# A change to a kernel

A Trainium2 kernel in Tile for eight cores. Each change is traced through the code before it is run; then its result is given, and at the end why.

## The inputs

From the reference program:

~~~python
D_MODEL = 1024
BATCH = 1
SEQ = 1024
DEPTH = 2
GRID_W = 64
CTX_LEN = 256
N_MIXERS = 2
D_RNN = 1024
RG_HEADS = 8
RG_BLOCK = D_RNN // RG_HEADS
RG_CONV = 4
RG_C = 8.0
POOL_WINDOWS = (2, 4, 8, 16)
N_POOL_GROUPS = len(POOL_WINDOWS)
POOL_GROUP = D_MODEL // N_POOL_GROUPS
D_FF = 3 * D_MODEL
FFN_CONV = 3
N_MOD = 6
N_RG_LAYERS = (DEPTH + 1) // 2
N_POOL_LAYERS = DEPTH // 2
EPS = 1e-6
kernel_name = "hybrid_rglru_pool_dit_trunk"
_drawn_inputs = setup_float32
def setup_float32(seed: int = 0) -> dict:
    key = jax.random.key(0)
    ks = iter(jax.random.split(key, 32))
    f32 = jnp.float32
    def nrm(shape, scale):
        return jax.random.normal(next(ks), shape, f32) * scale
    a0 = jax.random.uniform(next(ks), (N_RG_LAYERS, 2, D_RNN), f32, 0.9, 0.999)
    return {
        "x": nrm((BATCH, SEQ, D_MODEL), 1.0),
        "c": nrm((BATCH, D_MODEL), 1.0),
        "ctx": nrm((BATCH, CTX_LEN, D_MODEL), 1.0),
        "c_ctx": nrm((D_MODEL,), 1.0),
        "ada_w": nrm((DEPTH, D_MODEL, N_MOD * D_MODEL), 0.5 * D_MODEL ** -0.5),
        "ada_b": nrm((DEPTH, N_MOD * D_MODEL), 0.01),
        "norm_pre_mix": 1.0 + nrm((DEPTH, D_MODEL), 0.05),
        "norm_post_mix": 1.0 + nrm((DEPTH, D_MODEL), 0.05),
        "norm_pre_ffn": 1.0 + nrm((DEPTH, D_MODEL), 0.05),
        "norm_post_ffn": 1.0 + nrm((DEPTH, D_MODEL), 0.05),
        "rg_w_in": nrm((N_RG_LAYERS, D_MODEL, 2 * D_RNN), D_MODEL ** -0.5),
        "rg_conv_w": nrm((N_RG_LAYERS, RG_CONV, D_RNN), RG_CONV ** -0.5),
        "rg_conv_b": nrm((N_RG_LAYERS, D_RNN), 0.01),
        "rg_gate_a_w": nrm((N_RG_LAYERS, 2, RG_HEADS, RG_BLOCK, RG_BLOCK), RG_BLOCK ** -0.5),
        "rg_gate_a_b": nrm((N_RG_LAYERS, 2, D_RNN), 0.01),
        "rg_gate_x_w": nrm((N_RG_LAYERS, 2, RG_HEADS, RG_BLOCK, RG_BLOCK), RG_BLOCK ** -0.5),
        "rg_gate_x_b": nrm((N_RG_LAYERS, 2, D_RNN), 0.01),
        "rg_lambda": jnp.log(a0) - jnp.log1p(-a0),
        "rg_w_out": nrm((N_RG_LAYERS, D_RNN, D_MODEL), D_RNN ** -0.5),
        "pool_w": nrm((N_POOL_LAYERS, N_POOL_GROUPS, POOL_GROUP, POOL_GROUP), POOL_GROUP ** -0.5),
        "pool_b": nrm((N_POOL_LAYERS, D_MODEL), 0.01),
        "pool_scale": 1.0 + nrm((N_POOL_LAYERS, D_MODEL), 0.1),
        "ffn_w_up": nrm((DEPTH, D_MODEL, 2 * D_FF), D_MODEL ** -0.5),
        "ffn_conv_w": nrm((DEPTH, FFN_CONV, D_FF), FFN_CONV ** -0.5),
        "ffn_conv_b": nrm((DEPTH, D_FF), 0.01),
        "ffn_w_down": nrm((DEPTH, D_FF, D_MODEL), D_FF ** -0.5),
    }
def setup_float32(seed=0):
    import zlib
    import numpy as np
    out = dict(_drawn_inputs(seed))
    spreads = {}
    factors = {'ctx': 4.244,
     'norm_post_mix': 2.679,
     'norm_post_ffn': 2.917,
     'rg_conv_b': 6.093,
     'rg_gate_a_b': 39.289,
     'rg_gate_x_b': 23.543,
     'pool_b': 8.0,
     'ffn_conv_b': 8.0}
    for name, (base, spread) in spreads.items():
        noise = np.random.default_rng([zlib.crc32(name.encode()), seed]).standard_normal(out[name].shape)
        drawn = base * np.exp(spread * noise) if base else spread * noise
        out[name] = __import__('jax').numpy.asarray(drawn.astype(out[name].dtype))
    for name, factor in factors.items():
        out[name] = (out[name] * factor).astype(out[name].dtype)
    return out
def setup_inputs():
    return {k: jnp.asarray(v).astype(jnp.bfloat16) for k, v in setup_float32(0).items()}
~~~

## The kernel

This version passes the check below. Parts that the changes do not touch are left out, as marked.

~~~python
import numpy as np
import concourse.bass as bass
import concourse.tile as tile
from concourse import mybir
from concourse.libnrt import PhysicalAddress, get_dma_mask_from_physical, logical_to_physical_core_id
F32 = mybir.dt.float32
BF = mybir.dt.bfloat16
A = mybir.ActivationFunctionType
OP = mybir.AluOpType
ET = mybir.EngineType
GROUPS = [list(range(8))]
EPS = 1e-6
RSQRT = "abs_reciprocal_sqrt_and_small"
S8 = ("core_a", "core_b", "hbm")
CUT = ((0, 24), (24, 72), (72, 128))
WINDOWS = (2, 4, 8, 16)
PIECE = ((0, 80), (80, 128))
LEAD = 128 - CUT[1][1] - 2
RUN = LEAD + CUT[0][1] - 1
def input_shard_spec():
    return {
        "x": (None, S8, None),
# ... lines 23 to 40 left out
        def band(n):
            t = np.arange(n)
            lo, hi = np.clip(t - w // 2, 0, n), np.clip(t + w // 2, 0, n)
            s = np.arange(n)[:, None]
            return ((s >= lo[None]) & (s < hi[None])).astype(np.float32), (hi - lo).astype(np.float32)
# ... lines 46 to 68 left out
def body(tc, nc, ins, out, tabs, pid, P):
    v, act, pe, gp, sp = nc.vector, nc.scalar, nc.tensor, nc.gpsimd, nc.sync
    def after(d, on):
        tc.add_manual_dep(
            d.ins, on.ins.name,
            mybir.DependencyInfo(mybir.DependencyClass.Sync, mybir.DependencyReason.DATA),
            reason="order")
        return d
    def pt(shape, dt, name, **kw):
        return P.tile(shape, dt, name=name, **kw)
    class Exchange:
        def __init__(self, outs_):
            self.outs = outs_
            self.cm = tc.collective(replica_groups=GROUPS, shared_outs=outs_, sems=len(outs_))
        def __enter__(self):
            self.cc = self.cm.__enter__()
            return self
        def __exit__(self, *a):
            return self.cm.__exit__(*a)
        def send(self, i, mine, **kw):
            n = self.cc.remote_dma_broadcast_einops(self.outs[i], mine, remote_sem=self.cc.sems[i], **kw)
            self.cc.wait_inc(self.cc.sems[i], n, acquire=[self.outs[i]])
    GATHER = dict(repeat="R p f -> S p R f")
# ... lines 92 to 110 left out
    def carve(o, shape):
        n = int(np.prod(shape[1:]))
        t = arenaC[:, o:o + n]
        return t.rearrange("p (k n) -> p k n", k=shape[1]) if len(shape) == 3 else t
# ... lines 115 to 119 left out
    gw = pt([128, 4, 128], BF, "gw")
    gp.dma_start(out=ra_[16:112, :], in_=ins["ada_b"].rearrange("l (a b) -> (l a) b", b=128))
    gp.dma_start(out=ra_[0:16, :], in_=ins["norm_pre_mix"].rearrange("l (a b) -> (l a) b", b=128))
    sp.dma_start(out=x_in[:], in_=ins["x"][0])
    sp.dma_start(out=r0[0:1, :], in_=ins["c"])
# ... lines 125 to 128 left out
    for o, n, src in (
# ... lines 130 to 134 left out
        sp.dma_start(out=rs_[o:o + n, :], in_=src)
    gp.memset(ident[:], 0.0)
    gp.affine_select(out=ident[:], in_=ident[:], compare_op=OP.not_equal, fill=1.0, base=0,
                     pattern=[[-1, 128]], channel_multiplier=1)
    v.memset(mhalf[:], -0.5)
# ... lines 140 to 164 left out
    def small(name, n=1, p=128):
        return pt([p, n], F32, name)
    def by_core(t, c):
        return t.rearrange("p (r t) -> p r t", r=8)[:, :, CUT[c][0]:CUT[c][1]]
    def cols(ps, c):
        return ps[:, 0:8 * (CUT[c][1] - CUT[c][0])]
    def cols_r(ps, c):
        return cols(ps, c).rearrange("p (r i) -> p r i", r=8)
    def halves(t):
        return [t[:, 0:512], t[:, 512:1024]]
    def adab(l, o, n):
        return parA[:, 16 + 48 * l + o:16 + 48 * l + o + n]
    def mcols(l, j):
        return mod0[:, 8 * j:8 * j + 8, 0] if l == 0 else mod1[:, 8 * j:8 * j + 8]
    def pool_rstd(parts, n, name):
        m = small(name + "_m", p=n)
        v.tensor_scalar(m[:], parts[0], parts[1], EPS, OP.add, OP.add)
        r = small(name + "_r", p=n)
        gp.tensor_tensor(r[:], m[:], mhalf[0:n, :], OP.pow)
        return r
    def prefetch(func):
        act.activation(junk[:], epsc[:], func)
    def warm(n, ps, on=None):
        for i in range(n):
            m = pe.matmul(ps[:, 0:512], lhsT=ones_s[:], rhs=wz[:], start=True, stop=True)
            if i == 0 and on is not None:
                after(m, on)
# ... lines 192 to 204 left out
        def spread(h, ps_of):
            ps[h] = ps_of(f"{name}_p{h}")
            for i in range(2):
                pe.matmul(ps[h][:], lhsT=ones_s[:], rhs=d[:, i, 4 * h:4 * h + 4, :], start=(i == 0), stop=(i == 1))
        def finish(h):
            act.copy(row[:, 512 * h:512 * h + 512], ps[h][:])
        return row, spread, finish
    def load_up(l, gate):
        wv = ins["ffn_w_up"][l].rearrange("(k p) n -> p k n", p=128)
        for j in range(2):
            for q in range(2):
                d = sp.dma_start(out=wup[l][:, 4 * q:4 * q + 4, 384 * j:384 * j + 384],
                                 in_=wv[:, 4 * q:4 * q + 4, bass.ds(pid * 384 + 3072 * j, 384)])
                after(d, gate)
    def down_pieces(l):
        wv = ins["ffn_w_down"][l].rearrange("(r m p) n -> m p r n", r=8, m=3)
        ts = [pt([128, 8, 1024], BF, f"wd{l}{m}", tag=f"wd{m}") for m in range(3)]
        todo = [(m, q) for m in range(3) for q in range(4)]
        def load(n, gate):
            for _ in range(min(n, len(todo))):
                m, q = todo.pop(0)
                after(sp.dma_start(out=ts[m][:, 2 * q:2 * q + 2, :], in_=wv[m][:, 2 * q:2 * q + 2, :]), gate)
        return ts, load
    def shift_col(l):
        sh = pt([128, 8], BF, f"shf{l}")
        gp.tensor_copy(sh[:], mcols(l, 3))
        return sh
    def up_bias(l, sh, ps):
        for m in range(6):
            for k in range(8):
                pe.matmul(ps[:, m:m + 1], lhsT=wup[l][:, k, 128 * m:128 * m + 128], rhs=sh[:, k:k + 1],
                          start=(k == 0), stop=(k == 7))
        b = small(f"upb{l}", 6)
        return b, lambda eng: (eng.copy if eng is act else eng.tensor_copy)(b[:], ps[:, 0:6])
    def up_fold(l):
        af = small(f"af{l}", 8)
        v.scalar_tensor_tensor(af[:], mcols(l, 4), 1.0, parB[:, 16 + 8 * l:24 + 8 * l], OP.add, OP.mult)
        def fold(ks, eng):
            for k in ks:
                w = wup[l][:, k, :]
                if eng is act:
                    act.activation(w, w, A.Copy, scale=af[:, k:k + 1])
                else:
                    v.tensor_scalar(w, w, af[:, k:k + 1], None, OP.mult)
        return fold
    with tc.sbuf_pool(name="rg", bufs=1) as B, tc.psum_pool(name="smps", bufs=2) as SM:
        def bt(shape, dt, name, **kw):
            return B.tile(shape, dt, name=name, **kw)
        def sm(shape, dt, name):
            return SM.tile(shape, dt, name=name, tag="sm")
# ... lines 255 to 262 left out
        s0 = [small(f"x0s{h}") for h in range(2)]
        act.activation(sq[:], x_in[:, 0:512], A.Square, scale=1.0 / 32.0, accum_out=s0[0][:])
        sqd = bt([128, 512], BF, "sqd")
        v.scalar_tensor_tensor(sqd[:], x_in[:, 512:1024], 1.0 / 1024.0, x_in[:, 512:1024], OP.mult, OP.mult,
                               accum_out=s0[1][:])
        act.activation(th0[:], p0[:], A.Tanh, scale=0.5)
        prefetch(A.Softplus)
# ... lines 270 to 274 left out
        Z = zpool.__enter__()
        def zt(name, n=512, tag=None):
            return Z.tile([128, 512], F32, name=name, tag=tag or name)[:, 0:n]
# ... lines 278 to 287 left out
        for h in range(2):
            act.activation((sq, sqb)[h][0:32, :], ctx_in[:, 512 * h:512 * h + 512], A.Square, scale=1.0 / 32.0,
                           accum_out=sc0[h][:])
        ex.send(0, mA[:], **GATHER)
        for c in (0, 2, 1):
# ... lines 293 to 321 left out
        for s in range(2):
            gp.tensor_copy(shb[:, s], mod0[:, 0:8, s])
        for k in range(8):
            v.tensor_scalar(wlr[:, k, :], winr[:, k, :], acol[:, 0, k:k + 1], None, OP.mult)
# ... lines 326 to 332 left out
        def z_mm(c):
            for k in range(8):
                z = pe.matmul(cols(rec[c], c), lhsT=wlr[:, k, :], rhs=xall[c][:, :, k, :],
                              start=(k == 0), stop=(k == 7))
            return z
        def z_out(c):
            act.activation(by_core(rlv, c), cols_r(rec[c], c), A.Identity, bias=zb[:, 0:1])
# ... lines 340 to 371 left out
        after(sp.dma_start(out=wing, in_=wiv[:, :, bass.ds(pid * 128, 128)]), z)
        after(sp.dma_start(out=adaB, in_=ins["ada_w"][0, :, 2048:6144]), z)
# ... lines 374 to 383 left out
        def runs(t, at, last):
            w = t[:, at:at + 9 * 128].rearrange("p (j i) -> p j i", i=128)
            return w[:, 0:8, RUN:128] if last else w[:, :, 0:RUN]
        UB = 256 - LEAD
        sa = [bt([128, 1280], BF, f"sa{k}", tag=tg)[:, 0:5 * RUN].rearrange("p (j i) -> p j i", i=RUN)
              for k, tg in enumerate(("w0", "m0", "w1", "m1"))]
        VJ = 5
        def tap(k):
            return runs(rl, k, False)[:, 0:VJ]
# ... lines 393 to 408 left out
        v.tensor_scalar(ub[:, 0:256], cvc[:], cb, None, OP.add)
        gp.tensor_copy(ub[:, 1280:1536], ub[:, 0:256])
        v.tensor_scalar(cl[:], spl[:], 4.0, None, OP.mult)
        v.tensor_scalar(cln[:], spl[:], -4.0, None, OP.mult)
# ... lines 413 to 417 left out
        PS = gpool.__enter__()
        def gate_tile(d, which):
            return PS.tile([128, 1536], F32, name=f"gt{d}{which}", tag="big")
        def gate_runs(ps, d, last):
            o, i = runs(ps, 256 - 256 * d, last), runs(ub, UB, last)
            n = 8 if last else 9
            edges = [e for e in ((0, 2, 6, n) if d == 0 else (0, 4, 8, 9)) if e <= n]
            for a, b in zip(edges, edges[1:]):
                pe.matmul(o[:, a:b], lhsT=gw[:, 2 * d, :], rhs=i[:, a:b], start=True, stop=True)
        def gate_mm(d, which):
            ps = gate_tile(d, which)
            base = 0 if d == 0 else 256
            cuts = (LEAD, 512, 1024, LEAD + 1280)
            for a, b in zip(cuts, cuts[1:]):
                pe.matmul(ps[:, a:b], lhsT=gw[:, 2 * d + which, :], rhs=ub[:, base + a - LEAD:base + b - LEAD],
                          start=True, stop=True)
            return ps
        def gate_act(ps, d, which):
            th = bt([128, 1280], BF, f"th{d}{which}", tag=f"thi{d}")
            act.activation(th[:], ps[:, LEAD:LEAD + 1280], A.Tanh, scale=0.5, bias=hb[:, 2 * which + d:2 * which + d + 1])
            return th
        thf = [bt([128, 1408], F32, f"th{d}0", tag=f"thr{d}") for d in range(2)]
        def th_part(d, part):
            if part is None:
                at = LEAD + 1024 * d
                o, i = thf[d][:, at:at + 256], gtc[:, d]
            else:
                o, i = (runs(t, 256 - 256 * d, part) for t in (thf[d], gt[d]))
            act.activation(o, i, A.Tanh, scale=0.5, bias=hb[:, d:d + 1])
# ... lines 447 to 462 left out
        def exp_a(d, thr):
            a = bt([128, 1280], F32, f"a{d}")
            act.activation(a[:], thr, A.Exp, scale=cln[:, d:d + 1], bias=cln[:, d:d + 1])
            return a
        def tanh_t(d, thr):
            t = bt([128, 1280], BF, f"t{d}")
            act.activation(t[:], thr, A.Tanh, scale=cl[:, d:d + 1], bias=cl[:, d:d + 1])
            return t
        def w_of(d, thi):
            w = bt([128, 1280], BF, f"w{d}", tag=f"w{d}")
            v.scalar_tensor_tensor(w[:], thi[:], 1.0, ub[:, 256 * d:256 * d + 1280], OP.add, OP.mult)
            return w
        def q_of(d, a, eng):
            q = bt([128, 1280], BF, f"q{d}")
            eng.tensor_tensor(q[:], a[:], a[:], OP.mult)
            return q
        def v_of(d, q, t):
            v.scalar_tensor_tensor(t[:], q[:], 1.0, t[:], OP.add, OP.mult)
            return t
# ... lines 482 to 507 left out
        ex.send(0, mB[:], **GATHER)
        q1 = q_of(1, a1, gp)
        w0 = w_of(0, thi0)
        v0 = v_of(0, q0, t0)
# ... lines 512 to 514 left out
        def load_ada1(q, on):
            after(sp.dma_start(out=ada1[:, 1536 * q:1536 * q + 1536], in_=ins["ada_w"][1, :, 1536 * q:1536 * q + 1536]), on)
        load_ada1(0, zB)
        gpt = PS.tile([128, 1536], F32, name="gps", tag="big")
# ... lines 519 to 533 left out
        mps1 = PS.tile([128, 512], F32, name="mps1", tag="big")
# ... lines 535 to 537 left out
        def mul_w(d, lo, hi, b, w, eng=v):
            eng.tensor_tensor(b[:, lo:hi], b[:, lo:hi], w[:, lo:hi], OP.mult)
        def scan_part(d, lo, hi, b, h, a, first):
            if d == 0:
                init = 0.0 if first else h[:, lo - 1:lo]
                return v.tensor_tensor_scan(h[:, lo:hi], a[:, lo:hi], b[:, lo:hi], init, OP.mult, OP.add)
            init = 0.0 if first else h[:, hi:hi + 1]
            s = slice(hi - 1, lo - 1 if lo else None, -1)
            return v.tensor_tensor_scan(h[:, s], a[:, s], b[:, s], init, OP.mult, OP.add)
# ... lines 547 to 556 left out
        def fold_sum(g, dst, bias):
            for n in (4, 2, 1):
                gp.tensor_tensor(g[:, 0:n], g[:, 0:n], g[:, n:2 * n], OP.add)
            gp.tensor_tensor(dst, g[:, 0], bias, OP.add)
        fold_sum(gB, mod0[:, 16:48, 0], adab(0, 16, 32))
        mul_w(1, half, 1280, m1, w1, gp)
        mul_w(0, half, 1280, m0, w0, gp)
        mul_w(1, 0, half, m1, w1, gp)
        scan1 = scan_part(1, half, 1280, m1, h1, a1, True)
        scan_part(0, half, 1280, m0, h0, a0, False)
# ... lines 567 to 571 left out
        wps = PS.tile([128, 1536], F32, name="wps2", tag="big")
        warm(3, wps, on=scan1)
# ... lines 574 to 577 left out
        def out_part(i, rs, eng):
            lo, hi = ((0, C0), (C0, 128))[i]
            f, b, g = (t[:, rs, lo:hi] for t in lat)
            eng.tensor_tensor(gy[i][:, rs], f, b, OP.add)
            eng.tensor_tensor(gy[i][:, rs], gy[i][:, rs], g, OP.mult)
        gy = [bt([128, 8, n], BF, f"gy{i}") for i, n in enumerate((C0, 128 - C0))]
        out_part(1, slice(5, 8), gp)
        scan_part(1, 0, half, m1, h1, a1, False)
        out_part(0, slice(0, 8), v)
# ... lines 587 to 589 left out
        ex.__exit__(None, None, None)
        Gf, Gf_spread, Gf_done = make_row("Gf0", mcols(0, 5), parB[:, 32:40], gp)
        act.preload_act_table_set(RSQRT)
        gm = small("gm0", 8)
# ... lines 594 to 598 left out
    with tc.sbuf_pool(name="ffn", bufs=1, reuse_waits="tile") as C, \
            tc.psum_pool(name="fps", bufs=1, reuse_waits="tile") as PS:
        def ct(shape, dt, name, **kw):
            return C.tile(shape, dt, name=name, **kw)
        def ps_up(name, shape=(128, 512), dt=F32):
            return PS.tile(list(shape), dt, name=name, tag="up", bufs=6)
        def ps_y(name, shape=(128, 512)):
            return [PS.tile(list(shape), F32, name=f"{name}{h}", tag="y", bufs=2) for h in range(2)]
        def stage_feat(name, mm, gcol, xres, xnew, ex, base, loads, side, fill, late, ys=None):
# ... lines 608 to 611 left out
            def tmp(key, h):
                t[h][key] = ct([128, 8, ns[h]], BF, f"{name}{key}{h}", tag=f"st{key}{h}")
                return t[h][key]
            def mms(h, fbs):
                if h not in y:
                    y[h] = (PS.tile([128, 8, ns[h]], F32, name=f"{name}y{h}", tag="y", bufs=2) if h < 2
                            else ps_up(f"{name}y2", (128, 8, ns[h])))
                for fb in fbs:
                    mm(y[h], fb, h)
            def mean(h, i, key):
                msp[h, i] = ps_up(f"{name}ms{h}{i}", (128, ns[h]))
                for fb in range(8):
                    pe.matmul(msp[h, i][:], lhsT=ones_s[:], rhs=t[h][key][:, fb, :], start=(fb == 0), stop=(fb == 7))
            def rs(h, i):
                r = ct([128, 64], BF, f"{name}r{h}{i}", tag=f"str{h}{i}")[:, 0:ns[h]]
                act.activation(r, msp[h, i][:], A.Abs_reciprocal_sqrt, bias=epsc[:], scale=1.0 / 1024.0 if i else 1.0)
                return r.unsqueeze(1).to_broadcast([128, 8, ns[h]])
            def square(h):
                act.activation(tmp("sa", h)[:], y[h][:], A.Square, scale=1.0 / 32.0)
            def square2(h):
                v.tensor_tensor(tmp("sb", h)[:], xnew[:, :, hs[h]], xnew[:, :, hs[h]], OP.mult)
            def gain(h):
                v.tensor_tensor(tmp("yg", h)[:], y[h][:], gcol[:].unsqueeze(2).to_broadcast([128, 8, ns[h]]), OP.mult)
            def combine(h, r):
                tt = tmp("t", h)
                v.tensor_tensor(tt[:], t[h]["yg"][:], r, OP.mult)
                v.tensor_tensor(xnew[:, :, hs[h]], tt[:], xres[:, :, hs[h]], OP.add)
            def send(h, r):
                i = v.tensor_tensor(xT[h][:], xnew[:, :, hs[h]], r, OP.mult)
                ex.send(base + h, xT[h][:].rearrange("p k i -> p (k i)"), **GATHER)
                return i
# ... lines 643 to 661 left out
            if side:
                mms(1, range(8))
            if not side:
                gain(1)
            r = rs(0, 1)
            square(1)
            if not side:
                mms(2, range(2, 4))
            fill[0]()
            i = send(0, r)
            if side:
                gain(1)
            late(i)
            mean(1, 0, "sa")
            if not side:
                mms(2, range(4, 8))
            combine(1, rs(1, 0))
            square2(1)
            if not side:
                gain(2)
                square(2)
            fill[1]()
            def step0():
                mean(1, 1, "sb")
                send(1, rs(1, 1))
            def step1():
                mean(2, 0, "sa")
                combine(2, rs(2, 0))
                square2(2)
            def mix2():
                mms(2, range(8))
                gain(2)
                square(2)
            def last():
                mean(2, 1, "sb")
                send(2, rs(2, 1))
                ex.__exit__(None, None, None)
            return {0: step0, 1: mix2, 3: step1, 6: last} if side else {0: step0, 1: step1, 5: last}
        def to_tokens(src, dst, name):
            ps = ps_up(name, (128, 1024), BF)
            for fb in range(8):
                pe.transpose(ps[:, 128 * fb:128 * fb + 128], src[:, fb, :], ident[:])
            act.copy(dst[:], ps[:])
        def ffn(l, wd, load_wd, ubias, name, steps, tables=lambda i: None):
            wf = wup[l]
            ub = [ct([128, 1026], BF, f"{name}u{m}", tag=f"ub{m}") for m in range(3)]
            vb = [ct([128, 1024], BF, f"{name}v{m}", tag=f"vb{m}") for m in range(3)]
            for t in ub:
                v.memset(t[:, 0:1], 0.0)
                v.memset(t[:, 1025:1026], 0.0)
            def up(j, c, nload):
                ps = ps_up(f"{name}up{j}{c}")
                for k in range(8):
                    i = pe.matmul(cols(ps, c), lhsT=wf[:, k, 128 * j:128 * j + 128], rhs=xall[c][:, :, k, :],
                                  start=(k == 0), stop=(k == 7))
                load_wd(nload, i)
                if (j, c) == (5, 1):
                    tables(i)
                return ps
            def evac(ps, j, c):
                dst = ub[j][:, 1:1025] if j < 3 else vb[j - 3][:]
                act.activation(by_core(dst, c), cols_r(ps, c), A.Identity, bias=ubias[:, j:j + 1])
            def cw(k, m):
                o = 48 + 9 * l + 3 * k + m
                return parB[:, o:o + 1]
            gl, recv = {}, {}
            def conv(m):
                o = 66 + 3 * l + m
                c1 = ct([128, 1024], BF, f"{name}c1{m}", tag="c1", bufs=2)
                tp_ = ct([128, 2, 1024], BF, f"{name}tp{m}", tag="yg")
                tp = [tp_[:, k] for k in range(2)]
                v.tensor_scalar(c1[:], ub[m][:, 1:1025], cw(1, m), parB[:, o:o + 1], OP.mult, OP.add)
                for k in range(2):
                    v.tensor_scalar(tp[k], ub[m][:, 2 * k:2 * k + 1024], cw(2 * k, m), None, OP.mult)
                v.tensor_tensor(c1[:], c1[:], tp[0], OP.add)
                v.tensor_tensor(c1[:], c1[:], tp[1], OP.add)
                return c1
            def gelu(m, c1):
                g = ct([128, 1024], BF, f"{name}g{m}", tag="g", bufs=2)
                act.activation(g[:], c1[:], A.Gelu_apprx_tanh)
                gl[m] = g
            def glu(m, ex):
                a = ct([128, 1024], BF, f"{name}a{m}", tag="a", bufs=2)
                i = v.tensor_tensor(a[:], gl[m][:], vb[m][:], OP.mult)
                ex.send(m, a[:], **A2A)
                return i
            for i in range(12):
                c, j = divmod(i, 6)
                evac(up(j, c, (2, 2, 1, 1, 1, 0)[j] if c else j == 2), j, c)
                if i in steps:
                    steps[i]()
                if i == max(steps):
                    prefetch(A.Gelu_apprx_tanh)
            ps = [up(j, 2, j in (1, 4)) for j in range(6)]
            rv = [ct([128, 8, 128], BF, f"{name}ra{m}", tag=f"ra{m}") for m in range(3)]
            with Exchange([t[:] for t in rv]) as ex:
                evac(ps[0], 0, 2)
                c0 = conv(0)
                evac(ps[1], 1, 2)
                gelu(0, c0)
                c1 = conv(1)
                evac(ps[2], 2, 2)
                evac(ps[3], 3, 2)
                gelu(1, c1)
                glu(0, ex)
                c2 = conv(2)
                evac(ps[4], 4, 2)
                glu(1, ex)
                gelu(2, c2)
                evac(ps[5], 5, 2)
                act.preload_act_table_set(RSQRT)
                last = glu(2, ex)
            return rv, last
        def down_tok(rv, wd, y):
            for m in range(3):
                for t, (lo, hi) in zip(y, YCUT):
                    for r in range(8):
                        pe.matmul(t, lhsT=rv[m][:, r, :], rhs=wd[m][:, r, lo:hi],
                                  start=(m == 0 and r == 0), stop=(m == 2 and r == 7))
        gate1 = []
        def mm_out(y, fb, h):
            lo, hi = CUT[h]
            for r in range(8):
                gate1.append(pe.matmul(y[:, fb, :], lhsT=w_out[:, r, 128 * fb:128 * fb + 128],
                                       rhs=gya[0][:, r, :] if h == 0 else gya[1][:, r, lo - C0:hi - C0], start=(r == 0), stop=(r == 7)))
        wd0, load_wd0 = down_pieces(0)
        pw = ct([128, 8, 256], BF, "pw")
        psc = ct([128, 1024], BF, "psc")
        pbr = ct([1, 1024], BF, "pbr")
        def load_pool(i):
            after(sp.dma_start(out=pw[:], in_=ins["pool_w"][0].rearrange("g (k p) n -> p (g k) n", p=128)), i)
            after(sp.dma_start(out=psc[:], in_=ins["pool_scale"].to_broadcast([128, 1024])), i)
            after(sp.dma_start(out=pbr[:], in_=ins["pool_b"]), i)
        ex = Exchange([flat(xall[c]) for c in range(3)])
        ex.__enter__()
        steps = stage_feat("T1", mm_out, gm, resT, x1T, ex, 0, lambda: load_wd0(2, gate1[0]), None,
                           (lambda: [Gf_spread(h, ps_up) for h in range(2)], lambda: None, lambda: fold0(range(5, 6), v)), load_pool)
        def step4():
            to_tokens(x1T, x1, "x1p")
            gp.tensor_copy(sh1[:], mcols(1, 3))
            v.scalar_tensor_tensor(x1sq[:], x1[:], 1.0 / 1024.0, x1[:], OP.mult, OP.mult, accum_out=sxx[:])
            v.tensor_scalar(nsxx[:], sxx[:], -1.0, None, OP.mult)
            v.tensor_scalar(exx[:], sxx[:], EPS, None, OP.add)
        steps[6] = step4
        sh1 = pt([128, 8], BF, "shf1")
        x1sq = ct([128, 1024], BF, "x1sq", tag="g", bufs=2)
        sxx, nsxx, exx = small("T2sxx"), small("T2nsxx"), small("T2exx")
        def step2():
            Gf_done(0)
            Gf_done(1)
            fold_sum(gM1, mod1[:], adab(1, 0, 48))
        steps[4] = step2
        pbs = ct([128, 1024], BF, "pbs")
        gp.memset(pbs[:], 0.0)
        grp = pid // 2
        onehot = ct([128, 8], F32, "onehot")
        ic = pt([128, 1024], F32, "ic", tag="rowdiag")
        def load_tables(i):
            after(sp.dma_start(out=ic[:], in_=tabs["ic"][bass.ds(grp, 1)].to_broadcast([128, 1024])), i)
            after(sp.dma_start(out=onehot[:], in_=tabs["oh"][bass.ds(pid, 1)].to_broadcast([128, 8])), i)
        rv, first = ffn(0, wd0, load_wd0, ubias0, "f0", steps, load_tables)
        YCUT = ((0, 512), (512, 768), (768, 1024))
        y = [t[:, 0:hi - lo] for t, (lo, hi) in zip(ps_y("f0y") + [ps_up("f0y2")], YCUT)]
        down_tok(rv, wd0, y)
        load_up(1, first)
        Q = pt([128, 8, 1024], BF, "Q", tag="big16")
        qv = tabs["q"][bass.ds(grp, 1)].rearrange("g (s p) n -> p (g s) n", p=128)
        for q in range(4):
            after(sp.dma_start(out=Q[:, 2 * q:2 * q + 2], in_=qv[:, 2 * q:2 * q + 2]), first)
        amod = small("amod", 8)
        v.scalar_tensor_tensor(amod[:], mcols(1, 1), 1.0, parA[:, 8:16], OP.add, OP.mult)
        pws = ct([128, 8, 256], BF, "pws")
        v.tensor_tensor(pws[:].rearrange("p (g k) n -> p g k n", k=2), pw[:].rearrange("p (g k) n -> p g k n", k=2),
                        psc[:].rearrange("p (g n) -> p g n", g=4).unsqueeze(2).to_broadcast([128, 4, 2, 256]), OP.mult)
        v.tensor_tensor(pbs[0:1, :], pbr[:], psc[0:1, :], OP.mult)
        wps = ps_up("wps4")
        ub1, upb1 = up_bias(1, sh1, ps_up("ub1"))
        warm(7, wps)
        x2 = pt([128, 1024], BF, "x2", tag="x2")
        yg = ct([128, 1024], F32, "T2yg", tag="yg")
        sy = [small(f"T2sy{h}") for h in range(3)]
        syy = [small(f"T2syy{h}") for h in range(2)]
        sxy = [small(f"T2sxy{h}") for h in range(3)]
        ey, eb, es, ev2 = (small(f"T2{n}") for n in ("ey", "eb", "es", "ev2"))
        def sq_y(h):
            lo, hi = YCUT[h]
            act.activation(sqb[:, 0:hi - lo], y[h], A.Square, scale=1.0 / 32.0, accum_out=sy[h][:])
        def of_y(h):
            lo, hi = YCUT[h]
            v.tensor_tensor(yg[:, lo:hi], y[h], Gf[:, lo:hi], OP.mult)
        def of_yy(h):
            act.activation(sqb[:], halves(yg)[h], A.Square, scale=1.0 / 32.0, accum_out=syy[h][:])
        def of_xy(h):
            lo, hi = YCUT[h]
            v.scalar_tensor_tensor(sq[:, 0:hi - lo], yg[:, lo:hi], 2.0 / 1024.0, x1[:, lo:hi], OP.mult, OP.mult,
                                   accum_out=sxy[h][:])
        def rstd(name, src, bias):
            r = small(name)
            act.activation(r[:], src, A.Abs_reciprocal_sqrt, bias=bias)
            return r
        of_y(0)
        sq_y(0)
        of_xy(0)
        of_yy(0)
        of_y(1)
        sq_y(1)
        of_xy(1)
        v.tensor_scalar(ey[:], sy[0][:], sy[1][:], EPS, OP.add, OP.add)
        sq_y(2)
        of_y(2)
        r = rstd("T2r", sy[2][:], ey[:])
        of_yy(1)
        of_xy(2)
        gp.tensor_scalar(eb[:], syy[0][:], r[:], sxy[0][:], OP.mult, OP.add)
        gp.tensor_tensor(eb[:], eb[:], sxy[1][:], OP.add)
        gp.tensor_tensor(eb[:], eb[:], sxy[2][:], OP.add)
        gp.tensor_scalar(es[:], syy[1][:], r[:], eb[:], OP.mult, OP.add)
        gp.tensor_scalar(ev2[:], es[:], r[:], nsxx[:], OP.mult, OP.max)
        t0 = ct([128, 512], BF, "T2t", tag="T2t")
        act.activation(t0[:], halves(yg)[0], A.Copy, scale=r[:])
        v.scalar_tensor_tensor(halves(x2)[1], halves(yg)[1], r[:], halves(x1)[1], OP.mult, OP.add)
        v.tensor_tensor(halves(x2)[0], t0[:], halves(x1)[0], OP.add)
        r2 = rstd("T2r2", ev2[:], exx[:])
        v.tensor_scalar(xhat[:, 0:768], x2[:, 0:768], r2[:], None, OP.mult)
        act.activation(xhat[:, 768:1024], x2[:, 768:1024], A.Copy, scale=r2[:])
        xr = ct([128, 8, 128], BF, "xr")
        pr = [ct([128, 8, b - a], BF, f"pr{c}") for c, (a, b) in enumerate(CUT)]
        pT = [ct([128, 8, b - a], BF, f"pT{c}") for c, (a, b) in enumerate(CUT)]
        ex = Exchange([xr[:]] + [t[:] for t in pr] + [flat(xall[c]) for c in range(3)])
        ex.__enter__()
        if True:
            ex.send(0, xhat[:], **A2A)
            x2p = ps_up("x2p", (128, 8, 128), BF)
            for fb in range(8):
                gate2 = pe.transpose(x2p[:, fb, :], x2[:, 128 * fb:128 * fb + 128], ident[:])
            act.copy(resT[:], x2p[:])
            upb1(act)
            T3y = {c: PS.tile([128, 8, b - a], F32, name=f"T3y{c}", tag="y", bufs=2)
                   for c, (a, b) in enumerate(CUT[0:2])}
            def pool_bias(c):
                for fb in range(8):
                    pe.matmul(T3y[c][:, fb, :], lhsT=pbs[:, 128 * fb:128 * fb + 128], rhs=ones_s[:, slice(*CUT[c])],
                              start=(fb == 0), stop=False)
            pool_bias(0)
            pool_bias(1)
            warm(3, wps)
            ohm = ct([128, 8], F32, "ohm")
            asel = ct([128, 1], F32, "asel")
            v.tensor_tensor(ohm[:], onehot[:], amod[:], OP.mult)
            v.reduce_sum(asel[:], ohm[:], axis=mybir.AxisListType.X)
            gm1 = small("gm1", 8)
            v.tensor_tensor(gm1[:], mcols(1, 2), parB[:, 8:16], OP.mult)
            wd1, load_wd1 = down_pieces(1)
            load_wd1(1, gate2)
            fold = up_fold(1)
            fold(range(6, 8), act)
            reach = max(WINDOWS) // 2
            pq = [ps_up(f"pq{c}") for c in range(3)]
            def pool_mm(c, part):
                lo, hi = CUT[c]
                todo = []
                for s in range(8):
                    rr = [r for r in range(8) if 128 * r + hi > 64 * (2 * s - reach + 1)
                          and 128 * r + lo < 64 * (2 * s + 2 + reach)]
                    todo.append((8 - len(rr), s, rr[0], rr[-1] + 1))
                todo.sort()
                assert todo[0][0] == 0
                for k in part:
                    _, s, a, b = todo[k]
                    pe.matmul(cols_r(pq[c], c)[:, a:b], lhsT=xr[:, s, :], rhs=by_core(Q[:, s, :], c)[:, a:b],
                              start=(k == 0), stop=(k == 7))
            def pool_out(c):
                v.scalar_tensor_tensor(pT[c][:], cols_r(pq[c], c), asel[:], by_core(ic[:], c), OP.mult, OP.mult)
                ex.send(1 + c, pT[c][:].rearrange("p r i -> p (r i)"), **A2A)
            fold(range(5, 6), act)
            fold(range(1), v)
            for c in range(2):
                pool_mm(c, range(8))
                pool_out(c)
                fold(range(1 + 2 * c, 3 + 2 * c), v)
        def side0():
            pool_mm(2, range(2))
        def after_first(i):
            pool_out(2)
        gate3 = []
        def mm_pool(y, fb, h):
            lo, hi = CUT[h]
            for k in range(2):
                b = 2 * (fb // 2) + k
                gate3.append(pe.matmul(y[:, fb, :], lhsT=pws[:, b, 128 * (fb % 2):128 * (fb % 2) + 128],
                                       rhs=pr[h][:, b, :], start=False, stop=(k == 1 and fb == 7)))
        wps = ps_up("wps6")
        def bias2():
            T3y[2] = ps_up("T3y2", (128, 8, CUT[2][1] - CUT[2][0]))
            pool_bias(2)
        steps = stage_feat("T3", mm_pool, gm1, resT, x1T, ex, 4, lambda: load_wd1(1, gate3[0]),
                           (side0, lambda: pool_mm(2, range(2, 8))),
                           (lambda: warm(3, wps), lambda: [warm(1, wps), bias2()]), after_first, T3y)
        def landing(h, g, tag, eng):
            lo, hi = PIECE[h]
            t = pt([128, 7, 512], BF, f"ev{h}{g}", tag=tag)[0:hi - lo]
            eng.memset(t, 0.0)
            return t
        dst = []
        xres = (x1, x2)
        def step4():
            for h, (lo, hi) in enumerate(PIECE):
                if h == 0:
                    dst.append([landing(0, 0, "big16", gp), landing(0, 1, "wup0", gp)])
                ps = ps_up(f"x3p{h}", (128, 1024), BF)
                for fb in range(8):
                    pe.transpose(ps[0:hi - lo, 128 * fb:128 * fb + 128], x1T[:, fb, lo:hi], ident[:])
                act.copy(xres[h][0:hi - lo, :], ps[0:hi - lo, :])
        steps[8] = step4
        rv, _ = ffn(1, wd1, load_wd1, ub1, "f1", steps)
        gm3 = small("gm3", 8)
        v.tensor_tensor(gm3[:], mcols(1, 5), parB[:, 40:48], OP.mult)
        dst.append([landing(1, 0, "wup1", v), landing(1, 1, "xall2", v)])
        np_ = [hi - lo for lo, hi in PIECE]
        FBS = (slice(0, 6), slice(6, 8))
        y = [[t[:, 0:w * np_[h]].rearrange("p (k i) -> p k i", k=w) for t, w in zip(ts, (6, 2))]
             for h, ts in enumerate((ps_y("y4"), [ps_up(f"y4b{g}") for g in range(2)]))]
        ms = [ps_up(f"ms4{h}", (128, 1)) for h in range(2)]
        xop = [[ps_up(f"xo0{g}", (128, 512), BF) for g in range(2)], None]
        def down(h, m, fbs):
            for fb in fbs:
                for r in range(8):
                    pe.matmul(y[h][fb // 6][:, fb % 6, :], lhsT=wd1[m][:, r, 128 * fb:128 * fb + 128],
                              rhs=rv[m][:, r, slice(*PIECE[h])], start=(m == 0 and fb in (0, 6) and r == 0),
                              stop=(m == 2 and fb in (5, 7) and r == 7))
        def head(h):
            n = 8 * np_[h]
            fold = lambda t: t[:, 0:n].rearrange("p (k i) -> p k i", k=8)
            sa = fold(ct([128, 1024], BF, f"T4sa{h}", tag="c1", bufs=2))
            yg_ = fold(ct([128, 1024], BF, f"T4yg{h}", tag="g", bufs=2))
            def gain(g):
                return v.tensor_tensor(yg_[:, FBS[g]], y[h][g],
                                       gm3[:, FBS[g]].unsqueeze(2).to_broadcast([128, (6, 2)[g], np_[h]]), OP.mult)
            def square(g):
                return act.activation(sa[:, FBS[g]], y[h][g], A.Square, scale=1.0 / 32.0)
            for g in range(2):
                square(g)
                gain(g)
            return sa, yg_
        def finish(h, sa, yg_, between=lambda: None):
            n = np_[h]
            if xop[h] is None:
                xop[h] = [PS.tile([128, 512], BF, name=f"xo{h}{g}", tag="y", bufs=2) for g in range(2)]
            for fb in range(8):
                pe.matmul(ms[h][0:n, :], lhsT=sa[:, fb, :], rhs=ones_s[:, 0:1], start=(fb == 0), stop=(fb == 7))
            between()
            for g in (0, 1):
                for k in range(4):
                    pe.transpose(xop[h][g][0:n, 128 * k:128 * k + 128], yg_[:, 4 * g + k, :], ident[:])
            r = small(f"T4r{h}")[0:n, :]
            act.activation(r, ms[h][0:n, :], A.Abs_reciprocal_sqrt, bias=epsc[0:n, :])
            xo = ct([128, 1024], BF, f"T4x{h}", tag=f"vb{h}")[0:n, :]
            xr_ = halves(xres[h][0:n, :])
            t1 = ct([128, 512], BF, f"T4t{h}", tag="T2t")[0:n, :]
            act.activation(t1, xop[h][1][0:n, :], A.Copy, scale=r)
            v.scalar_tensor_tensor(halves(xo)[0], xop[h][0][0:n, :], r, xr_[0], OP.mult, OP.add)
            v.tensor_tensor(halves(xo)[1], t1, xr_[1], OP.add)
            return halves(xo)
        dsts = dst[0] + dst[1]
        ov = out[0].rearrange("(r t) n -> t r n", r=8)
        with tc.collective(replica_groups=GROUPS, shared_outs=dsts, sems=4) as cc:
            for m in range(3):
                down(0, m, range(8))
            part = head(0)
            down(1, 0, range(2))
            xo = [finish(0, *part, lambda: down(1, 0, range(2, 5)))]
            down(1, 0, range(5, 8))
            down(1, 1, range(8))
            down(1, 2, range(8))
            xo.append(finish(1, *head(1)))
            for arm in tc.SwitchCoreId([ET.Pool, ET.SP], n=256):
                rank = arm.logical % 8
                phys = [logical_to_physical_core_id(arm.logical - rank + q, arm.node_id_4, trn_type="TRN2")
                        for q in range(8)]
                mask = [get_dma_mask_from_physical(p, phys[0]) for p in phys]
                to = PhysicalAddress.from_phys(phys[0])
                if rank == 0:
                    cc.wait_entry_barrier(synchronizes=dsts)
                for h in range(2):
                    if rank == 0:
                        for g in range(2):
                            sp.dma_start(out=ov[slice(*PIECE[h]), 0, 512 * g:512 * g + 512], in_=xo[h][g])
                    for g in range(2):
                        sem, src, land = cc.sems[2 * h + g], xo[h][g], dst[h][g]
                        if rank:
                            cc.remote_dma(land[:, rank - 1], src, remote_sem=sem, pid=to.pnc,
                                          routing_id=to.rid, dma_engine_mask=mask[rank])
                            continue
                        cc.wait_inc(sem, sum(bin(m).count("1") for m in mask[1:]), acquire=[land])
                        where = ov[slice(*PIECE[h]), :, 512 * g:512 * g + 512]
                        sp.dma_start(out=where[:, 1:8], in_=land)
~~~

## The check

Each version is built for the chip and then run in the instruction-level simulator with its race detector on. The run must end, and the outputs must be finite and agree with the reference within bounds. A version can fail by a data race, a semaphore race, a deadlock, NaN or inf, wrong values, a read of memory that it has not written, or a refusal by the build. The simulator fills memory that was never written with NaN and refuses most reads of bytes that still belong to an earlier tile. Tile gives a tile its slot at its first write; tiles of one tag take their slots in the order in which the code first writes them, while other ready work may be reordered; a deadlock over slots is found when the kernel is built.

## Change 1, to the kernel above

~~~diff
--- before.py
+++ after.py
@@ -859,11 +859,13 @@
             r = small(name)
             act.activation(r[:], src, A.Abs_reciprocal_sqrt, bias=bias)
             return r
+        sqp = ct([128, 512], F32, "sqp")
         of_y(0)
         sq_y(0)
+        gp.scalar_tensor_tensor(sqp[:], halves(yg)[0], 1.0 / 1024.0, halves(yg)[0], OP.mult, OP.mult,
+                                accum_out=syy[0][:])
+        of_y(1)
         of_xy(0)
-        of_yy(0)
-        of_y(1)
         sq_y(1)
         of_xy(1)
         v.tensor_scalar(ey[:], sy[0][:], sy[1][:], EPS, OP.add, OP.add)
~~~

### Trace

1. The diff, hunk by hunk.
   - A new SBUF tile `sqp`, [128, 512] F32, 2048 bytes per partition, in pool `C` under a tag of its own.
   - A new `gp.scalar_tensor_tensor` reads `halves(yg)[0]` twice, writes `sqp` and accumulates into `syy[0]`.
   - `of_yy(0)` is removed. It was a ScalarE Square of the same half into `sqb`, accumulating into `syy[0]`.
   - `of_y(1)` moves above `of_xy(0)`. No PSUM tile, semaphore or exchange changes.

2. Value of `syy[0]`. The removed line gives the sum of (yg/32)^2, which is the sum of yg^2/1024. The new line gives (yg * 1/1024) * yg, summed over 512 columns if `accum_out` sums with the last op in the way `sqd` and `x1sq` use it on VectorE. `x1sq` is printed as `v.scalar_tensor_tensor(x1sq[:], x1[:], 1.0 / 1024.0, x1[:], OP.mult, OP.mult, accum_out=sxx[:])`, the identical operand form. The scale agrees.

3. Are the bytes of the half written first? `halves(yg)[0]` is columns 0:512. `of_y(0)` has `lo, hi = YCUT[0] = (0, 512)` and writes `yg[:, 0:512]` before the new line in program order. The cross-engine edge VectorE to GpSimd is one that Tile tracks. Nothing later rewrites `yg`: `of_y(1)` writes 512:768 and `of_y(2)` writes 768:1024. Closed.

4. Does moving `of_y(1)` change anything? It reads `y[1]` and `Gf[:, 512:768]`, and writes a disjoint range of `yg`. `of_xy(0)` reads `yg[:, 0:512]`. `of_xy(1)` still follows `of_y(1)`, and `of_yy(1)`, reading 512:1024, still follows `of_y(2)`. `sq_y(1)` reads `y[1]` on ScalarE while `of_y(1)` reads the same bank on VectorE; that pair existed before, and Tile's bank tracker serializes two engines in one bank. Closed by that tracker.

5. Scratch buffers. `sqb` loses one writer on ScalarE, and `sq_y(0)`, `sq_y(1)`, `sq_y(2)`, `of_yy(1)` still write it in queue order. No result is read from it here. `sqp` has one writer and no reader. No slot is shared, so no cycle can arise over it. Its growth is 2 KiB; the total over all pools cannot be formed, because many allocations are left out.

6. Consumer of `syy[0]`. `gp.tensor_scalar(eb[:], syy[0][:], r[:], sxy[0][:], OP.mult, OP.add)` comes later on the same engine. Each partition is read by the core that wrote it, and Tile tracks the access of `accum_out` as a written operand. The other operands come from `r` (ScalarE) and `sxy[0]` (VectorE), neither of which depends on `sqp`. No wait loop forms.

7. Neighbours on GpSimd. Among the compute calls before it stand `gp.tensor_copy(sh1[:], ...)`, `fold_sum(gM1, ...)` and the `pbs` memset, all independent; after it stands the `eb` chain. Its two SBUF inputs can contend with VectorE for the shared read interface, which costs time only.

8. Is the instruction legal for GpSimd? All operands lie in SBUF, so the rule against PSUM is met: `yg` is a `ct` tile, not `y`. The operation itself remains. Every printed compute call on `gp` is `tensor_tensor`, `tensor_scalar` without accumulator, `tensor_copy`, `memset` or `affine_select`. Every printed `scalar_tensor_tensor` and every `accum_out` sits on `v` or `act`.

9. What the accumulator is. The Trainium skill's page on advanced engine details lists a per-partition accumulator variable, for a fused op plus reduce, among the VectorE properties. Its VectorE page describes an op with accumulator output as a main instruction plus an accumulator read in the Vector datapath. Its ScalarE activation-tables page gives ACTIVATE an accumulator. The GPSIMD reference describes Q7 cores running a software loop per opcode, with no accumulator output described and no fused scalar-tensor-tensor form. The new call therefore asks GpSimd for a unit that the described hardware places on two other engines. The skill does not say outright that the build refuses it, so this is a strong suspicion and not a proof.

10. Weighing. Data flow, ordering, scale and slots all come out clean. The riskiest new access is the GpSimd `accum_out=syy[0][:]`. If the builder accepts it, the dataflow of step 6 leads to correct values. If it applies engine rules, it stops there before any simulation. The second risk is 2 KiB of SBUF, which also would be a refusal. The forecast is a refusal by the build, with a pass as the alternative.

Verdict before the run: the build refuses it (chance of passing: 35 in 100).

### Result

The version was refused by the build.

~~~text
ValueError: I-1545: Engine Pool is invalid for TensorScalarPtr instruction. Must be DVE. A scalar_tensor_tensor runs only on the Vector engine (DVE), and the compiler refuses the program. Use nc.vector.scalar_tensor_tensor
~~~

## Trying a fix

Steps 8 and 9 found this fault: message I-1545 names engine Pool, which is `gp`, for the TensorScalarPtr instruction that the new `gp.scalar_tensor_tensor` becomes. VectorE must issue it; ScalarE stays relieved of `of_yy(0)`, and `of_y(1)` stays early. No other printed `gp` call has that form.

~~~diff
--- before.py
+++ after.py
@@ -863,6 +863,6 @@
         of_y(0)
         sq_y(0)
-        gp.scalar_tensor_tensor(sqp[:], halves(yg)[0], 1.0 / 1024.0, halves(yg)[0], OP.mult, OP.mult,
-                                accum_out=syy[0][:])
+        v.scalar_tensor_tensor(sqp[:], halves(yg)[0], 1.0 / 1024.0, halves(yg)[0], OP.mult, OP.mult,
+                               accum_out=syy[0][:])
         of_y(1)
         of_xy(0)
~~~

The call now has the operand form of `x1sq` and `sqd` on VectorE, after `of_y(0)` on the same engine, and Tile orders its `accum_out` before the GpSimd read of `syy[0]`. Its two inputs are the same slice, so they start in one quadrant. The sum is the removed one up to rounding. The refusal may have hidden a lack of space for the 2048 bytes per partition of `sqp`, which the printed allocations cannot exclude; a pass is more likely. Chance of passing: 87 in 100.

The patched version passed the check.

The check accepts the call on VectorE with the operands unchanged, so the patch cures the fault, though the version was not run on a chip. It also shows that the space for `sqp` was there. ScalarE stays rid of `of_yy(0)` and `of_y(1)` stays early; given up is GpSimd as the place of the sum. The values were checked only through the outputs and their bounds.

## Why change 1 failed

What decides the case is which engine has the instruction: a `scalar_tensor_tensor` belongs to the Vector engine alone, whatever its operands, ordering and scale. The rule comes from the build's message, which does not speak of the accumulator output, the memory of the operands or space. Before the change a ScalarE Square with `accum_out` filled `syy[0]`, and the `gp` calls of the `eb` chain were only `tensor_scalar` and `tensor_tensor`, so nothing broke it.

On a chip. The build refuses this version, so no program exists and nothing reaches a chip.

The trace in hindsight. The forecast of a refusal was right, but its reason was only partly so. Step 8 raised the right doubt by setting the new call against the printed `gp` calls. Step 9 touched on the missing fused form, but drew its conclusion from the accumulator, saying that the call "asks GpSimd for a unit" placed elsewhere. Step 10 misplaces the fault in "The riskiest new access is the GpSimd `accum_out=syy[0][:]`": the message refuses the scalar_tensor_tensor itself on Pool. Whether Pool would take an accumulator output on another instruction stays open. The space for `sqp`, the second risk of step 10, is no fault: the patched version keeps the tile and passes. Steps 2 to 5 hold on recount, and the patched version passes with the scale, the early `of_y(1)` and the tiles they describe. What steps 3, 6 and 7 say of the call as a GpSimd instruction was not run.

To carry over. When a change moves a compute call from one engine to another, check that the exact instruction exists on the new engine before tracing its data. A `scalar_tensor_tensor` put on `gp` is refused here, however clean its ordering and values.
